# A change to a kernel

A Trainium2 kernel in Tile for eight cores. Each change is traced through the code before it is run; then its result is given, and at the end why.

## The inputs

From the reference program:

~~~python
D_MODEL = 1024
BATCH = 1
SEQ = 1024
DEPTH = 1
CHUNK = 64
Q_BLOCK = 2 * CHUNK
D_MIX = D_MODEL
ATTN_HEADS = 8
HEAD_DIM = 64
D_ATTN = ATTN_HEADS * HEAD_DIM
D_CONV = D_MIX - D_ATTN
CONV_WIDTH = 3
N_EXPERTS = 32
TOP_K = 4
D_EXPERT = D_MODEL
SWIGLU_LIMIT = 7.0
SWIGLU_ALPHA = 1.702
MOE_BLOCK = 128
N_MOD = 6
EPS = 1e-6
SPLITS = (D_ATTN, 2 * D_ATTN, 3 * D_ATTN, 3 * D_ATTN + ATTN_HEADS,
          3 * D_ATTN + ATTN_HEADS + D_CONV, 3 * D_ATTN + ATTN_HEADS + 2 * D_CONV)
D_IN_PROJ = 3 * D_ATTN + ATTN_HEADS + 3 * D_CONV
kernel_name = "hybrid_fox_shortconv_moe_adaln"
_drawn_inputs = setup_float32
def setup_float32(seed: int = 0) -> dict:
    key = jax.random.key(0)
    ks = jax.random.split(key, 20)
    L, D = DEPTH, D_MODEL
    nrm = jax.random.normal
    return {
        "x": nrm(ks[0], (BATCH, SEQ, D), jnp.float32),
        "c": nrm(ks[1], (BATCH, D), jnp.float32),
        "w_ada": nrm(ks[2], (L, D, N_MOD * D), jnp.float32) * (0.5 * D ** -0.5),
        "b_ada": nrm(ks[3], (L, N_MOD * D), jnp.float32) * 0.01,
        "norm1_w": 1.0 + 0.1 * nrm(ks[4], (L, D), jnp.float32),
        "w_in": nrm(ks[5], (L, D, D_IN_PROJ), jnp.float32) * D ** -0.5,
        "b_forget": 3.0 + 0.5 * nrm(ks[6], (L, ATTN_HEADS), jnp.float32),
        "q_norm_w": 1.0 + 0.1 * nrm(ks[7], (L, HEAD_DIM), jnp.float32),
        "k_norm_w": 1.0 + 0.1 * nrm(ks[8], (L, HEAD_DIM), jnp.float32),
        "conv_w": nrm(ks[9], (L, CONV_WIDTH, D_CONV), jnp.float32) * CONV_WIDTH ** -0.5,
        "attn_out_norm_w": 1.0 + 0.1 * nrm(ks[10], (L, D_ATTN), jnp.float32),
        "conv_out_norm_w": 1.0 + 0.1 * nrm(ks[11], (L, D_CONV), jnp.float32),
        "w_out": nrm(ks[12], (L, D_MIX, D), jnp.float32) * D_MIX ** -0.5,
        "norm2_w": 1.0 + 0.1 * nrm(ks[13], (L, D), jnp.float32),
        "w_router": nrm(ks[14], (L, D, N_EXPERTS), jnp.float32) * D ** -0.5,
        "b_router": nrm(ks[15], (L, N_EXPERTS), jnp.float32) * 0.01,
        "w_gate_up": nrm(ks[16], (L, N_EXPERTS, D, 2 * D_EXPERT), jnp.float32) * D ** -0.5,
        "b_gate_up": nrm(ks[17], (L, N_EXPERTS, 2 * D_EXPERT), jnp.float32) * 0.01,
        "w_down": nrm(ks[18], (L, N_EXPERTS, D_EXPERT, D), jnp.float32) * D_EXPERT ** -0.5,
        "b_down": nrm(ks[19], (L, N_EXPERTS, D), jnp.float32) * 0.01,
    }
def setup_float32(seed=0):
    import zlib
    import numpy as np
    out = dict(_drawn_inputs(seed))
    spreads = {}
    factors = {'b_ada': 3.027,
     'q_norm_w': 3.563,
     'k_norm_w': 3.945,
     'b_router': 6.101,
     'b_gate_up': 29.273,
     'b_down': 35.677}
    for name, (base, spread) in spreads.items():
        noise = np.random.default_rng([zlib.crc32(name.encode()), seed]).standard_normal(out[name].shape)
        drawn = base * np.exp(spread * noise) if base else spread * noise
        out[name] = __import__('jax').numpy.asarray(drawn.astype(out[name].dtype))
    for name, factor in factors.items():
        out[name] = (out[name] * factor).astype(out[name].dtype)
    return out
def setup_inputs():
    return {k: jnp.asarray(v).astype(jnp.bfloat16) for k, v in setup_float32(0).items()}
~~~

## The kernel

This version passes the check below. Parts that the changes do not touch are left out, as marked.

~~~python
from contextlib import ExitStack
import concourse.bass as bass
from concourse import dve_ops, mybir
from concourse.kernels.custom_comms.mesh import tile_mesh_allgather_device
from concourse.replica_groups import get_cc_xor_peer_info
BF = mybir.dt.bfloat16
F32 = mybir.dt.float32
I32 = mybir.dt.int32
ACTF = mybir.ActivationFunctionType
OP = mybir.AluOpType
AX = mybir.AxisListType
ET = mybir.EngineType
RG = [list(range(8))]
EPS = 1e-6
M8 = ("core_a", "core_b", "hbm")
NBK = 3
CH = 128 * NBK
NJ = 3
NB9 = NBK * NJ
def input_shard_spec():
    return {
        "w_ada": (None, None, M8),
        "b_ada": (None, M8),
        "b_forget": (None, M8),
        "conv_w": (None, None, M8),
        "w_gate_up": (None, M8, None, None),
        "b_gate_up": (None, M8, None),
        "w_down": (None, M8, None, None),
        "b_down": (None, M8, None),
    }
def kernel(tc, ins, outs):
    nc = tc.nc
    V, S, G, T = nc.vector, nc.scalar, nc.gpsimd, nc.tensor
# ... lines 34 to 36 left out
    def dep(a, b):
        tc.add_manual_dep(
            a.ins, b.ins.name,
            mybir.DependencyInfo(mybir.DependencyClass.Sync, mybir.DependencyReason.DATA),
            reason="throttle",
        )
    with es:
        es.enter_context(tc.manual_schedule())
        cp = es.enter_context(tc.sbuf_pool(name="const", bufs=1))
        wp = es.enter_context(tc.sbuf_pool(name="wts", bufs=1))
        pp = es.enter_context(tc.psum_pool(name="ps", bufs=1))
        dp = es.enter_context(tc.tile_pool(name="dr", bufs=1, space=bass.MemoryType.DRAM))
        def ps(name, shape=(128, 512), dt=F32, bufs=8):
            return pp.tile(list(shape), dt, name=name, tag="ps", bufs=bufs)
        hg = dp.tile([1024, 1024], BF, name="hg")
        acc = [dp.tile([1024 + CH, 512], BF, name=f"acc{c}") for c in range(2)]
        pW = tc.sbuf_pool(name="pW", bufs=1, side="right")
        pw = pW.__enter__()
        wout = pw.tile([128, 8, 1024], BF, name="wout")
        pO = tc.sbuf_pool(name="pO", bufs=1)
        po_ = pO.__enter__()
        xT = po_.tile([128, 8, 1024], BF, name="xT")
        wpj = po_.tile([128, 8, 392], BF, name="wpj")
        wps = po_.tile([128, 8, 392], BF, name="wps")
        pA = tc.sbuf_pool(name="pA", bufs=1)
        pa = pA.__enter__()
        wada = pa.tile([128, 8, 768], BF, name="wada")
        xt = []
        def xload(t):
            xt.append(pa.tile([128, 1024], BF, name=f"x{t}", tag="xt", bufs=5))
            nc.sync.dma_start(out=xt[t][:], in_=x[0, t * 128:(t + 1) * 128, :])
        c8 = cp.tile([8, 128], BF, name="c8")
        vA = cp.tile([14, 128], BF, name="vA")
        vB = cp.tile([16, 128], BF, name="vB")
        vC = cp.tile([96, 128], BF, name="vC")
        vD = cp.tile([2, 64], BF, name="vD")
        def rows(dst, src, eng=nc.scalar):
            return eng.dma_start(out=dst, in_=src.rearrange("o (k p) -> (o k) p", p=128))
        rows(c8[:], ins["c"][:, :])
# ... lines 76 to 87 left out
        def win_load(c0, off):
            nc.sync.dma_start(out=wpj[:, :, c0:c0 + 64], in_=win[:, :, bass.ds(pid * 64 + off, 64)])
# ... lines 90 to 93 left out
        ident = cp.tile([128, 128], BF, name="ident")
        G.memset(ident[:], 1.0)
        G.affine_select(out=ident[:], in_=ident[:], pattern=[[-1, 128]], compare_op=OP.is_equal, fill=0.0, base=0, channel_multiplier=1)
        ones = cp.tile([128, 128], BF, name="ones")
        V.memset(ones[:], 1.0)
        ones32 = cp.tile([128, 128], F32, name="ones32")
        V.memset(ones32[:], 1.0)
        u_inc = cp.tile([128, 128], F32, name="u_inc")
        G.memset(u_inc[:], 1.0)
        G.affine_select(out=u_inc[:], in_=u_inc[:], pattern=[[1, 128]], compare_op=OP.is_ge, fill=0.0, base=0, channel_multiplier=-1)
        mask_qk = cp.tile([128, 128], BF, name="mask_qk")
        G.memset(mask_qk[:], 0.0)
        G.affine_select(out=mask_qk[:], in_=mask_qk[:], pattern=[[-1, 128]], compare_op=OP.is_ge, fill=-30000.0, base=0, channel_multiplier=1)
        mask_kq = cp.tile([128, 128], BF, name="mask_kq")
        G.memset(mask_kq[:], 0.0)
        G.affine_select(out=mask_kq[:], in_=mask_kq[:], pattern=[[1, 128]], compare_op=OP.is_ge, fill=-30000.0, base=0, channel_multiplier=-1)
        def shift(base, name):
            m = cp.tile([128, 128], BF, name=name)
            G.memset(m[:], 1.0)
            G.affine_select(out=m[:], in_=m[:], pattern=[[-1, 128]], compare_op=OP.is_equal, fill=0.0, base=base, channel_multiplier=1)
            return m
# ... lines 115 to 118 left out
        u_str = cp.tile([128, 128], BF, name="u_str")
        V.tensor_tensor(u_str[:], u_inc[:], ident[:], OP.subtract)
        iota_q = cp.tile([128, 128], BF, name="iota_q")
        G.iota(iota_q[:], [[1, 128]], base=0, channel_multiplier=0, allow_small_or_imprecise_dtypes=True)
        iota_p = cp.tile([128, 1], F32, name="iota_p")
        G.iota(iota_p[:], [[0, 1]], base=0, channel_multiplier=1, allow_small_or_imprecise_dtypes=True)
        iota_9 = cp.tile([128, NB9], BF, name="iota_9")
        G.iota(iota_9[:], [[1, NB9]], base=0, channel_multiplier=0, allow_small_or_imprecise_dtypes=True)
        iota_r = cp.tile([128, 24], BF, name="iota_r")
        G.iota(iota_r[:], [[0, 3], [128, 8]], base=0, channel_multiplier=0, allow_small_or_imprecise_dtypes=True)
        segm = cp.tile([128, 4, 8], F32, name="segm")
        V.memset(segm[:], 1.0)
        V.memset(segm[:, :, 0:1], 0.0)
        v4 = cp.tile([128, 8], F32, name="v4")
        V.memset(v4[:], 3e38)
        qkw = cp.tile([66, 1], F32, name="qkw")
        V.memset(qkw[:], 1.0)
        dump = cp.tile([128, NB9], F32, name="dump")
# ... lines 137 to 139 left out
        def rsqrt_pair(d0, s0, d1, s1, scale):
            va = cp.tile([128, 2], F32, name="nv_p")
            aa = cp.tile([128, 2], F32, name="na_p")
# ... lines 143 to 152 left out
        def rsqrt(dst, src, n, scale):
            nt_n[0] += 1
            i = nt_n[0]
            v = cp.tile([128, n], F32, name=f"nv_{i}")
            a = cp.tile([128, n], F32, name=f"na_{i}")
# ... lines 158 to 166 left out
        def cols(src, n, m, name):
            p = ps("pvec", (128, 128), BF)
            T.transpose(p[0:m, 0:n], src, ident[0:n, 0:n])
            d = cp.tile([m, n], F32, name=name)
            V.tensor_copy(out=d[:], in_=p[0:m, 0:n])
            return d
        cpz = ps("pc", (128, 8), BF)
        T.transpose(cpz[:], c8[:], ident[0:8, 0:8])
        sil = cp.tile([128, 8], BF, name="sil")
        ce = cp.tile([128, 8], F32, name="ce")
# ... lines 177 to 186 left out
        modsh = cp.tile([128, 6], F32, name="modsh")
        V.tensor_tensor(modsh[:], mps[:], vtA[:, 8:14], OP.add)
        moda = cp.tile([128, 8, 6], F32, name="moda")
# ... lines 190 to 192 left out
        a1 = cp.tile([128, 8], F32, name="a1")
        a2 = cp.tile([128, 8], F32, name="a2")
        v16 = cp.tile([128, 56], BF, name="v16")
        ss = cp.tile([128, 8], F32, name="ss")
        rs = cp.tile([128, 8], F32, name="rs")
        def xstep(t):
            onv = t in (3, 6)
            junk = pa.tile([128, 1024], BF, name="junk", tag=f"junk{onv}", bufs=1)
# ... lines 201 to 214 left out
        V.tensor_copy(out=v16[:, 0:48], in_=mod)
        V.tensor_copy(out=v16[:, 48:56], in_=a2[:])
        for c0, off in ((193, 1544), (257, 2056), (321, 2568)):
            win_load(c0, off)
        bf_b = cp.tile([128, 1], BF, name="bf_b")
        cwb = cp.tile([128, 3, 64], BF, name="cwb")
        xown = pw.tile([128, 1024], BF, name="xown")
        brow = cp.tile([1, 32], BF, name="brow")
        wr = cp.tile([128, 8, 32], BF, name="wr")
# ... lines 224 to 230 left out
        def pf(dst, src):
            d = nc.sync.dma_start(out=dst, in_=src)
            if len(hist) >= depth[0]:
                dep(d, hist[-depth[0]])
            hist.append(d)
            if small:
                a, b = small.pop(0)
                nc.sync.dma_start(out=a, in_=b)
        def gsrc(e, k):
            return ins["w_gate_up"][0, e, k * 128:(k + 1) * 128, :]
        def dsrc(e, k):
            return ins["w_down"][0, e, k * 128:(k + 1) * 128, :]
        wgu, wdn = {}, {}
        def load_expert(e, wgu_only=False, wdn_only=False):
            if not wdn_only:
                g_ = wp.tile([128, 8, 2048], BF, name=f"wgu{e}", tag="wgu", bufs=2)
                wgu[e] = [g_[:, k, :] for k in range(8)]
                load_slabs(e, range(8), ())
            if not wgu_only:
                d_ = wp.tile([128, 8, 1024], BF, name=f"wdn{e}", tag="wdn", bufs=2)
                wdn[e] = [d_[:, k, :] for k in range(8)]
                load_slabs(e, (), range(2) if e == 1 else range(8))
        def load_slabs(e, gk, dk):
            for h in range(2):
                for k in gk:
                    hs = slice(h * 512, (h + 1) * 512)
                    pf(wgu[e][k].rearrange("p (g f) -> p g f", g=2)[:, :, hs], gsrc(e, k).rearrange("p (g f) -> p g f", g=2)[:, :, hs])
            for k in dk:
                pf(wdn[e][k][:, :], dsrc(e, k))
# ... lines 260 to 263 left out
        zt = pw.tile([128, 1024], BF, name="zt")
# ... lines 265 to 272 left out
        def bcast_mm(c0):
            out_ = []
            for h in range(2):
                p = ps("pb", (128, 4, 128))
                for k in range(4):
                    c = c0 + 4 * h + k
                    T.matmul(p[:, k, :], lhsT=v16[:, c:c + 1].broadcast_to([128, 128]), rhs=ident[:], start=True, stop=True, skip_group_check=True)
                out_.append(p)
            return out_
        def bcast(c0, o, eng):
            for h, p in enumerate(bcast_mm(c0)):
                eng(o[:, h * 512:(h + 1) * 512], p[:].rearrange("p a b -> p (a b)"))
        def vcopy(o, i):
            V.tensor_copy(out=o, in_=i)
        g1b = pw.tile([128, 1024], BF, name="g1b")
        a2b = pw.tile([128, 1024], BF, name="a2b")
        sh2b = pw.tile([128, 1024], BF, name="sh2b")
        def scale_w(c0, c1):
            for k in range(8):
                if k % 2:
                    S.activation(wps[:, k, c0:c1], wpj[:, k, c0:c1], ACTF.Copy, scale=a1[:, k:k + 1])
                else:
                    V.tensor_scalar(wps[:, k, c0:c1], wpj[:, k, c0:c1], a1[:, k:k + 1], None, OP.mult)
        bias = po_.tile([128, 385], F32, name="bias")
        def bias_mm(c0, c1):
            p = ps("pbias")
            for k in range(8):
                T.matmul(p[:, 0:c1 - c0], lhsT=v16[:, k:k + 1].broadcast_to([128, 128]), rhs=wpj[:, k, c0:c1], start=(k == 0), stop=(k == 7))
            S.copy(bias[:, c0:c1], p[:, 0:c1 - c0])
        qkv = po_.tile([128, 8, 193], F32, name="qkv")
        sq = po_.tile([128, 8, 128], BF, name="sq")
        ssq = cp.tile([128, 8, 2], F32, name="ssq")
        dmy = cp.tile([128, 1], F32, name="dmy")
        hp = [slice(2 * i, 2 * i + 2) for i in range(4)]
        def proj(hh):
            pv = ps("pv", (128, 2, 256))
            for t in range(2):
                tt = 2 * hh + t
                for k in range(8):
                    T.matmul(pv[:, t, 0:193], lhsT=xT[:, k, tt * 128:(tt + 1) * 128], rhs=wps[:, k, 0:193], start=(k == 0), stop=(k == 7), skip_group_check=True)
            return pv
        def proj_evac(hh, pv):
            for t in range(2):
                tt = 2 * hh + t
                V.scalar_tensor_tensor(qkv[:, tt, :], pv[:, t, 0:193], rs[:, tt:tt + 1], bias[:, 0:193], OP.mult, OP.add)
            S.activation(sq[:, hp[hh], :], qkv[:, hp[hh], 0:128], ACTF.Square)
        def sq_sum(hh):
            V.tensor_reduce(ssq[:, hp[hh], :].rearrange("p a b -> p (a b)"), sq[:, hp[hh], :].rearrange("p a (g d) -> p (a g) d", d=64), AX.X, OP.add)
# ... lines 321 to 342 left out
        pA.__exit__(None, None, None)
        pB = tc.sbuf_pool(name="pB", bufs=1)
        pb = pB.__enter__()
        zf = cp.tile([128, 8], F32, name="zf")
        lf = cp.tile([128, 8], F32, name="lf")
        bf32 = cp.tile([128, 1], F32, name="bf32")
        V.tensor_copy(out=bf32[:], in_=bf_b[:])
        V.tensor_scalar(zf[:], qkv[:, :, 192], bf32[:], -1.0, OP.add, OP.mult)
        S.activation(lf[:], zf[:], ACTF.Softplus)
        sq_sum(3)
        rq = cp.tile([128, 8, 2], F32, name="rq")
        rsqrt(rq[:].rearrange("p a b -> p (a b)"), ssq[:].rearrange("p a b -> p (a b)"), 16, 1.0 / 64)
        qtok = pb.tile([128, 8, 68], BF, name="qtok")
        ktok = pb.tile([128, 8, 68], BF, name="ktok")
        vaug = pb.tile([128, 8, 65], BF, name="vaug")
# ... lines 358 to 360 left out
        G.tensor_copy(out=vaug[:, :, 0:64], in_=qkv[:, :, 128:192])
# ... lines 362 to 364 left out
        lfp = cp.tile([128, 8], F32, name="lfp")
# ... lines 366 to 368 left out
        ncum = cp.tile([128, 8], F32, name="ncum")
        kaug = pb.tile([68, 1024], BF, name="kaug")
        qaug = pb.tile([68, 1024], BF, name="qaug")
        cv = pb.tile([128, 8, 192], BF, name="cv")
        def conv_proj(hh):
            pv = ps("pc2", (128, 2, 256))
            for t in range(2):
                tt = 2 * hh + t
                for k in range(8):
                    T.matmul(pv[:, t, 0:192], lhsT=xT[:, k, tt * 128:(tt + 1) * 128], rhs=wps[:, k, 193:385], start=(k == 0), stop=(k == 7), skip_group_check=True)
            for t in range(2):
                tt = 2 * hh + t
                S.activation(cv[:, tt, :], pv[:, t, 0:192], ACTF.Copy, scale=rs[:, tt:tt + 1])
        conv_proj(0)
        conv_proj(1)
        conv_proj(2)
        conv_proj(3)
        S.activation(dmy[:], lf[:, 0:1], ACTF.Exp)
        pq = ps("pq", (128, 8, 128), BF)
        for t in range(8):
            T.transpose(pq[0:66, t, :], qtok[:, t, 0:66], ident[:])
        pcum = ps("pcum", (128, 8))
        T.matmul(pcum[:], lhsT=u_inc[:], rhs=lf[:], start=True, stop=False)
        T.matmul(pcum[:], lhsT=ones32[:], rhs=lfp[:], start=False, stop=True)
        V.tensor_copy(out=ncum[:], in_=pcum[:])
        V.tensor_copy(out=ktok[:, :, 64], in_=ncum[:])
        V.tensor_tensor(ktok[:, :, 65], ncum[:], ktok[:, :, 64], OP.subtract)
        pqf = pq[0:66].rearrange("p a b -> p (a b)")
        V.tensor_scalar(qaug[0:66, 0:512], pqf[:, 0:512], qkw[:], None, OP.mult)
        S.activation(qaug[0:66, 512:1024], pqf[:, 512:1024], ACTF.Copy, scale=qkw[:])
        pk = ps("pk", (128, 8, 128), BF)
        pkf = pk[0:68].rearrange("p a b -> p (a b)")
        for t in range(8):
            T.transpose(pk[0:68, t, :], ktok[:, t, :], ident[:])
        S.copy(kaug[:, 512:1024], pkf[:, 512:1024])
        V.tensor_copy(out=kaug[:, 0:512], in_=pkf[:, 0:512])
        zc = pb.tile([128, 8, 64], BF, name="zc")
        zw = [pb.tile([128, 8, 64], BF, name=f"zw{j}") for j in range(3)]
        def conv_elem():
            G.tensor_tensor(cv[:, :, 64:192], cv[:, :, 64:192], bias[:, 257:385].unsqueeze(1).broadcast_to([128, 8, 128]), OP.add)
            G.tensor_tensor(zc[:], cv[:, :, 64:128], cv[:, :, 128:192], OP.mult)
            for j in range(3):
                G.tensor_tensor(zw[j][:], zc[:], cwb[:, j:j + 1, :].broadcast_to([128, 8, 64]), OP.mult)
            G.tensor_tensor(cv[:, :, 0:64], cv[:, :, 0:64], bias[:, 193:257].unsqueeze(1).broadcast_to([128, 8, 64]), OP.add)
        wr2 = cp.tile([128, 8, 32], BF, name="wr2")
        rbias = cp.tile([128, 32], F32, name="rbias")
        bu1 = cp.tile([128, 64], F32, name="bu1")
        def router_bias():
            prb = ps("prb", (128, 32))
            for k in range(8):
                T.matmul(prb[:], lhsT=v16[:, 24 + k:25 + k].broadcast_to([128, 128]), rhs=wr[:, k, :], start=(k == 0), stop=False)
            T.matmul(prb[:], lhsT=ones[0:1, :], rhs=brow[:], start=False, stop=True)
            S.copy(rbias[:], prb[:])
            G.tensor_tensor(wr2[:], wr[:], a2[:].unsqueeze(2).broadcast_to([128, 8, 32]), OP.mult)
        def wout_scale(eng, kr):
            for k in kr:
                eng.tensor_tensor(wout[:, k, :], wout[:, k, :], g1b[:], OP.mult)
        def warm(n, w=512):
            pw_ = ps("pwarm")
            for _ in range(n):
                T.matmul(pw_[:, 0:w], lhsT=ones[:], rhs=g1b[:, 0:w], start=True, stop=True)
        m2 = cp.tile([128, 4, 2], F32, name="m2")
        mx = cp.tile([128, 8], F32, name="mx")
        ptA = pb.tile([128, 2688], BF, name="ptA")
        pt = [ptA[:, 0:1024], ptA[:, 1024:1920], ptA[:, 1920:2688]] + [pb.tile([128, 1024 - 128 * j], BF, name=f"pt{j}")[:] for j in range(3, 8)]
        send = pb.tile([128, 8, 64], BF, name="send")
        sendc = pb.tile([128, 8, 64], BF, name="sendc")
        rec = pw.tile([128, 8, 64], BF, name="rec")
        recc = pw.tile([128, 8, 64], BF, name="recc")
        def pass1(i):
            for c in range(i // 4 + 1):
                w = min(512, (i + 1) * 128 - c * 512)
                diag = (i // 4) == c
                p = ps("ps1")
                T.matmul(p[:, 0:w], lhsT=qaug[0:66, i * 128:(i + 1) * 128], rhs=kaug[0:66, c * 512:c * 512 + w], start=True, stop=not diag, skip_group_check=True)
                if diag:
                    T.matmul(p[:, w - 128:w], lhsT=ident[:], rhs=mask_qk[:], start=False, stop=True, skip_group_check=True)
                V.tensor_reduce(mx[:, i:i + 1] if i < 4 else m2[:, i - 4, c:c + 1], p[:, 0:w], AX.X, OP.max)
        def mkdiag(c):
            hs = slice(4 * c, 4 * c + 4)
            if c:
                V.tensor_reduce(mx[:, hs], m2[:], AX.X, OP.max)
            V.tensor_scalar(qtok[:, hs, 66], mx[:, hs], -1.0, None, OP.mult)
            V.scalar_tensor_tensor(qtok[:, hs, 67], mx[:, hs], -1.0, qtok[:, hs, 66], OP.mult, OP.subtract)
            p = ps("pmt", (128, 4, 128), BF)
            for t in range(4):
                T.transpose(p[0:4, t, :], qtok[:, 4 * c + t, 64:68], ident[:])
            V.tensor_copy(out=qaug[64:68, c * 512:(c + 1) * 512], in_=p[0:4].rearrange("p a b -> p (a b)"))
        def pass2(c):
            for j in range(8):
                q0 = max(j * 128, c * 512)
                q1 = (c + 1) * 512
                if q0 >= q1:
# ... lines 462 to 464 left out
                diag = q0 == j * 128
                T.matmul(p[:, 0:w], lhsT=kaug[:, j * 128:(j + 1) * 128], rhs=qaug[:, q0:q1], start=True, stop=not diag, skip_group_check=True)
                if diag:
                    T.matmul(p[:, 0:128], lhsT=ident[:], rhs=mask_kq[:], start=False, stop=True, skip_group_check=True)
                S.activation(pt[j][:, q0 - 128 * j:q1 - 128 * j], p[:, 0:w], ACTF.Exp)
        def pvmm(c):
            po = ps("po", (128, 4, 128))
            for t in range(4):
                i = 4 * c + t
                for j in range(i + 1):
                    T.matmul(po[:, t, 0:65], lhsT=pt[j][:, (i - j) * 128:(i - j + 1) * 128], rhs=vaug[:, j, :], start=(j == 0), stop=(j == i), skip_group_check=True)
            return po
        def pv_out(c, po):
            rl = cp.tile([128, 4], F32, name="rl", tag="rl", bufs=2)
            V.reciprocal(rl[:], po[:, :, 64])
            V.tensor_tensor(send[:, 4 * c:4 * c + 4, :], po[:, :, 0:64], rl[:].unsqueeze(2).broadcast_to([128, 4, 64]), OP.mult)
        wout_scale(G, (4, 5, 6))
        with tc.collective(replica_groups=RG, shared_outs=[rec[:], recc[:]], sems=2) as cc:
            def a2a(q, dst, src):
                inc = cc.remote_dma_broadcast_einops(dst[:], src[:], remote_sem=cc.sems[q], rearrange="R P S F -> S P R F")
                cc.wait_inc(cc.sems[q], inc, acquire=[dst[:]])
# ... lines 486 to 500 left out
            py = ps("py", (128, 8, 64))
            T.matmul(py[:], lhsT=ident[:], rhs=zw[2][:], start=True, stop=False, skip_group_check=True)
            T.matmul(py[:], lhsT=sh1m[:], rhs=zw[1][:], start=False, stop=False, skip_group_check=True)
            T.matmul(py[:], lhsT=sh2m[:], rhs=zw[0][:], start=False, stop=False, skip_group_check=True)
            T.matmul(py[:, 1:8, :], lhsT=xs1m[:], rhs=zw[1][:, 0:7, :], start=False, stop=False, skip_group_check=True)
            T.matmul(py[:, 1:8, :], lhsT=xs2m[:], rhs=zw[0][:, 0:7, :], start=False, stop=True, skip_group_check=True)
            V.tensor_tensor(sendc[:], py[:], cv[:, :, 0:64], OP.mult)
            a2a(0, recc, sendc)
# ... lines 509 to 516 left out
        g2s = cp.tile([128, 8], F32, name="g2s")
        bdg = cp.tile([128, 32], F32, name="bdg")
        V.tensor_scalar(g2s[:], v16[:, 40:48], 1.0 / 1.702, None, OP.mult)
        for e in range(4):
            V.tensor_tensor(bdg[:, 8 * e:8 * e + 8], vtC[:, 64 + 8 * e:72 + 8 * e], v16[:, 40:48], OP.mult)
        bcast(48, a2b, S.copy)
        pB.__exit__(None, None, None)
        pO.__exit__(None, None, None)
        pL3 = es.enter_context(tc.sbuf_pool(name="pL3", bufs=1, reuse_waits="tile"))
        wgu[2] = [pL3.tile([128, 2048], BF, name=f"wgu2_{k}")[:] for k in range(8)]
        pP = tc.sbuf_pool(name="post", bufs=1)
        pp_ = pP.__enter__()
        x1 = pp_.tile([128, 1024], F32, name="x1")
        s3 = cp.tile([128, 2], F32, name="s3")
        x1b = cp.tile([128, 1024], BF, name="x1b")
        j2 = pp_.tile([128, 8, 64], BF, name="j2")
        j3 = pp_.tile([128, 1024], BF, name="j3")
        mxT = pp_.tile([128, 8, 128], BF, name="mxT")
        h2T = pp_.tile([128, 8, 128], BF, name="h2T")
        r2 = [cp.tile([128, 1], F32, name=f"r2{a}") for a in range(2)]
        ss2 = [cp.tile([128, 1], F32, name=f"ss2{a}") for a in range(2)]
        pbl = bcast_mm(24)
        def turn_in(src):
            pmx = ps("pmx", (128, 4, 128), BF)
            for b in range(4):
                T.transpose(pmx[:, b, :], src[:].rearrange("p a b -> p (a b)")[:, 128 * b:128 * b + 128], ident[:])
            return pmx
        def project(a, h):
            p = ps(f"pw{a}{h}")
            for k in range(4):
                T.matmul(p[:], lhsT=mxT[:, 4 * a + k, :], rhs=wout[:, 4 * a + k, h * 512:(h + 1) * 512], start=(k == 0), stop=(k == 3))
            return p
        wrec = cp.tile([128, 8, 16], F32, name="wrec")
        cB = tc.collective(replica_groups=RG, shared_outs=[wrec[:], hg[:]], sems=2)
        cc = cB.__enter__()
        h2 = pp_.tile([128, 1024], BF, name="h2")
        h2f = [pp_.tile([128, 512], F32, name=f"h2f{h}") for h in range(2)]
        pm1 = turn_in(recc)
        warm(9)
        S.activation(j2[:], recc[:], ACTF.Square, accum_out=ss2[1][:])
        pm0 = turn_in(rec)
        S.activation(j2[:], rec[:], ACTF.Square, accum_out=ss2[0][:])
        for i, p in enumerate(pbl):
            S.copy(sh2b[:, i * 512:(i + 1) * 512], p[:].rearrange("p a b -> p (a b)"))
# ... lines 561 to 567 left out
        for h in range(2):
            hs = slice(h * 512, (h + 1) * 512)
            pwc, pwa = pws[h]
            V.scalar_tensor_tensor(x1[:, hs], pwc[:], r2[1][:], xown[:, hs], OP.mult, OP.add)
            V.scalar_tensor_tensor(x1b[:, hs], pwa[:], r2[0][:], x1[:, hs], OP.mult, OP.add)
            S.activation(j3[:, hs], x1b[:, hs], ACTF.Square, accum_out=s3[:, h:h + 1])
            G.tensor_tensor(h2f[h][:], x1b[:, hs], a2b[:, hs], OP.mult)
            p = ps("ph", (128, 4, 128), BF)
            for k in range(4):
                T.transpose(p[:, k, :], x1b[:, (4 * h + k) * 128:(4 * h + k + 1) * 128], ident[:])
            ph.append(p)
        V.tensor_copy(out=h2T[:, 0:4, :], in_=ph[0][:])
        S.copy(h2T[:, 4:8, :], ph[1][:])
        s3s = cp.tile([128, 1], F32, name="s3s")
        V.tensor_tensor(s3s[:], s3[:, 0:1], s3[:, 1:2], OP.add)
        r3 = cp.tile([128, 1], F32, name="r3")
# ... lines 584 to 587 left out
        lg = cp.tile([128, 32], F32, name="lg")
        V.scalar_tensor_tensor(lg[:], plg[:], r3[:], rbias[:], OP.mult, OP.add)
        v8 = cp.tile([128, 8], F32, name="v8")
        V.max(v8[:], lg[:])
        V.tensor_copy(out=v4[:, 0:4], in_=v8[:, 0:4])
        nv1 = cp.tile([128, 1], F32, name="nv1")
        V.tensor_scalar(nv1[:], v8[:, 0:1], -1.0, None, OP.mult)
        lgr = cp.tile([128, 32], F32, name="lgr")
        V.match_replace(lgr[:], v4[:], lg[:], 3e38)
        wsend = cp.tile([128, 8, 16], F32, name="wsend")
        msk = cp.tile([128, 32], BF, name="msk")
        S.activation(h2f[1][:], h2f[1][:], ACTF.Copy, scale=r3[:])
        G.tensor_tensor(h2[:, 512:1024], h2f[1][:], sh2b[:, 512:1024], OP.add)
        V.tensor_scalar(msk[:], lgr[:], 1e38, None, OP.is_ge)
        ex = cp.tile([128, 32], F32, name="ex")
        S.activation(ex[:], lg[:], ACTF.Exp, bias=nv1[:])
        S.activation(dmy[:], ex[:, 0:1], ACTF.Silu)
        ppl = ps("ppl", (128, 2, 32))
        T.matmul(ppl[:, 0, :], lhsT=u_str[:], rhs=msk[:], start=True, stop=True, skip_group_check=True)
        T.matmul(ppl[:, 1, :], lhsT=ones[:], rhs=msk[:], start=True, stop=True, skip_group_check=True)
        wsum = cp.tile([128, 1], F32, name="wsum")
        exm = cp.tile([128, 32], F32, name="exm")
        V.scalar_tensor_tensor(exm[:], ex[:], 1.0, msk[:], OP.mult, OP.mult, accum_out=wsum[:])
        V.tensor_copy(out=wsend[:, :, 4:8], in_=msk[:].rearrange("p (s e) -> p s e", e=4))
        V.reciprocal(wsum[:], wsum[:])
        V.tensor_copy(out=wsend[:, :, 8:12], in_=ppl[:, 0, :].rearrange("p (s e) -> p s e", e=4))
        V.tensor_copy(out=wsend[:, :, 12:16], in_=ppl[:, 1, :].rearrange("p (s e) -> p s e", e=4))
# ... lines 615 to 622 left out
        pW.__exit__(None, None, None)
        pL = es.enter_context(tc.sbuf_pool(name="pL", bufs=1, side="right", reuse_waits="tile"))
        mp = es.enter_context(tc.sbuf_pool(name="moe", bufs=1, reuse_waits="tile"))
        wdn[2] = [pL.tile([128, 1024], BF, name=f"wdn2_{k}")[:] for k in range(8)]
        tot = cp.tile([128, 4, 8], F32, name="tot")
        V.tensor_copy(out=tot[:], in_=wrec[:, :, 12:16].rearrange("p r e -> p e r"))
        inc = cp.tile([128, 4, 8], F32, name="inc")
        V.tensor_tensor_scan(inc[:].rearrange("p a b -> p (a b)"), segm[:].rearrange("p a b -> p (a b)"), tot[:].rearrange("p a b -> p (a b)"), 0.0, OP.mult, OP.add)
        pos = cp.tile([128, 4, 8], F32, name="pos")
        qf = cp.tile([128, 4, 8], BF, name="qf")
        bf = cp.tile([128, 4, 8], F32, name="bfk")
        bi = cp.tile([128, 4, 8], I32, name="bi")
        bfb = cp.tile([128, 4, 8], BF, name="bfb")
        whi = cp.tile([128, 4, 8], BF, name="whi")
        wlo = cp.tile([128, 4, 8], BF, name="wlo")
        wkv = wrec[:, :, 0:4].rearrange("p r e -> p e r")
        V.tensor_copy(out=whi[:], in_=wkv)
# ... lines 640 to 643 left out
        V.tensor_copy(out=bf[:], in_=bi[:])
# ... lines 645 to 647 left out
        cnt = cp.tile([128, 5 + 4 * NJ], F32, name="cnt")
        cnti = cp.tile([128, 5 + 4 * NJ], I32, name="cnti")
        def counts():
            V.tensor_copy(out=cnt[:, 0:4], in_=inc[:, :, 7])
            for j in range(NJ):
                V.tensor_scalar(cnt[:, 4 + 4 * j:8 + 4 * j], cnt[:, 0:4], -float(CH * j), 1.0, OP.add, OP.max)
            V.tensor_reduce(cnt[:, 4 + 4 * NJ:], cnt[:, 0:4], AX.X, OP.max)
            V.tensor_scalar(cnt[:, 4:4 + 4 * NJ], cnt[:, 4:4 + 4 * NJ], float(CH), None, OP.min)
            V.tensor_copy(out=cnti[:], in_=cnt[:])
        gidx, sidx, roww = {}, {}, {}
        def tables(es_, between=None):
            n, e0 = len(es_), es_[0]
            ohs = []
            vals = mp.tile([128, n * 8, 5, NB9], BF, name="vals", tag=f"vals{n}", bufs=1)
            ev = slice(e0, e0 + n)
            def flat(t):
                return t[:, ev, :].rearrange("p a b -> p (a b)").unsqueeze(2).broadcast_to([128, n * 8, NB9])
            asel = vals[:, :, 4, :]
            V.tensor_tensor(asel, iota_9[:].unsqueeze(1).broadcast_to([128, n * 8, NB9]), flat(bfb), OP.is_equal)
            for e in es_:
                oh = mp.tile([128, 8, 128], BF, name="oh", tag="yr" if n == 1 else "oh", bufs=3)
                V.tensor_tensor(oh[:], iota_q[:].unsqueeze(1).broadcast_to([128, 8, 128]), qf[:, e, :].unsqueeze(2).broadcast_to([128, 8, 128]), OP.is_equal)
                ohs.append(oh)
            V.tensor_scalar(vals[:, :, 0, :], asel, iota_p[:], None, OP.mult)
            V.tensor_tensor(vals[:, :, 1, :], asel, iota_r[:, 0:n * 8].unsqueeze(2).broadcast_to([128, n * 8, NB9]), OP.mult)
            for v, srcv in ((2, whi), (3, wlo)):
                V.tensor_tensor(vals[:, :, v, :], asel, flat(srcv), OP.mult)
            if between:
                between()
            pidx = ps("pidx", (128, n, 5 * NB9))
            for q in range(n):
                for r in range(8):
                    T.matmul(pidx[:, q, :], lhsT=ohs[q][:, r, :], rhs=vals[:, 8 * q + r, :, :].rearrange("p a b -> p (a b)"), start=(r == 0), stop=(r == 7), skip_group_check=True)
            return pidx
        def tables_out(es_, pidx, sfx=""):
            n = len(es_)
            tb = mp.tile([128, n, 5, NB9], F32, name="tb", tag=f"tb{n}", bufs=1)
            V.tensor_copy(out=tb[:].rearrange("p a b c -> p a (b c)"), in_=pidx[:])
            tok = cp.tile([128, n, NB9], F32, name=f"tok{es_[0]}{sfx}")
            V.tensor_tensor(tok[:], tb[:, :, 0, :], tb[:, :, 1, :], OP.add)
            sf = cp.tile([128, n, NB9], F32, name=f"sf{es_[0]}{sfx}")
            V.tensor_scalar(sf[:], tb[:, :, 4, :], -1.0, 1.0, OP.mult, OP.add)
            gi = cp.tile([128, n, NB9], I32, name=f"gidx{es_[0]}{sfx}")
            V.tensor_copy(out=gi[:], in_=tok[:])
            rw = cp.tile([128, n, NB9], F32, name=f"roww{es_[0]}{sfx}")
            V.tensor_tensor(rw[:], tb[:, :, 2, :], tb[:, :, 3, :], OP.add)
            V.tensor_tensor(sf[:], sf[:], dump[:].unsqueeze(1).broadcast_to([128, n, NB9]), OP.mult)
            si = cp.tile([128, n, NB9], I32, name=f"sidx{es_[0]}{sfx}")
            V.tensor_tensor(si[:], sf[:], tok[:], OP.add)
            for q, e in enumerate(es_):
                gidx[e], sidx[e], roww[e] = gi[:, q, :], si[:, q, :], rw[:, q, :]
        XTb = [mp.tile([128, 8, CH], BF, name="XT")] * 2
        act = mp.tile([128, 8, CH], BF, name="act")
        yT = mp.tile([128, 8, CH], BF, name="yT")
        sb = [mp.tile([128, CH], BF, name=f"sb{i}") for i in range(3)]
        ub = [mp.tile([128, CH], BF, name=f"ub{i}") for i in range(3)]
        bc1024 = nc.gpsimd.to_reg(1023)
        bcacc = nc.gpsimd.to_reg(1023 + CH)
        gins = {}
        def gather(e, j):
            xgs = []
            for b in range(NBK):
                i = NBK * j + b
                xg = mp.tile([128, 1024], BF, name="xg", tag="xg" if j == 0 else "yr", bufs=3)
                gins[b] = G.indirect_dma_start(out=xg[:], out_offset=None, in_=hg[:], in_offset=bass.IndirectOffsetOnAxis(ap=gidx[e][:, i:i + 1], axis=0), bounds_check=bc1024, oob_is_err=False)
                xgs.append(xg)
            return xgs
        def spread(e, xgs, br, act_only=False):
            XT = XTb[e % 2]
            for b in br:
                p = ps("pxg", (128, 8, 128), BF)
                for k in range(8):
                    T.transpose(p[:, k, :], xgs[b][:, k * 128:(k + 1) * 128], ident[:])
                if b == 1 and not act_only:
                    V.tensor_copy(out=XT[:, :, b * 128:(b + 1) * 128], in_=p[:])
                elif b == 2 and act_only:
                    S.copy(XT[:, 0:4, b * 128:(b + 1) * 128], p[:, 0:4, :])
                    V.tensor_copy(out=XT[:, 4:8, b * 128:(b + 1) * 128], in_=p[:, 4:8, :])
                else:
                    S.copy(XT[:, :, b * 128:(b + 1) * 128], p[:])
        def regs(e, j):
            shp = []
            for eng, E in ((T, ET.PE), (S, ET.Activation), (V, ET.DVE)):
                ci = 4 + 4 * j + e
                v = nc.values_load(cnti[0:1, ci:ci + 1], engines=[E], min_val=1, max_val=CH, skip_runtime_bounds_check_because="the counts are clamped to 1..CH before they are stored")
                r = eng.shape_register(4 * j + e)
                eng.move_shape([r], [[(1, v)]])
                shp.append(r)
            return shp
        def gateup(e, shp, hr):
            rp, ra, rv = shp
            XT = XTb[e % 2]
            for h in hr:
                pg_ = ps("pgate")
                pu_ = ps("pup")
                for k in range(8):
                    T.matmul(pg_[:, 0:CH].shape_from_register(rp), lhsT=wgu[e][k][:, h * 128:(h + 1) * 128], rhs=XT[:, k, :].shape_from_register(rp), start=(k == 0), stop=(k == 7))
                for k in range(8):
                    T.matmul(pu_[:, 0:CH].shape_from_register(rp), lhsT=wgu[e][k][:, 1024 + h * 128:1024 + (h + 1) * 128], rhs=XT[:, k, :].shape_from_register(rp), start=(k == 0), stop=(k == 7))
                s_ = sb[h % 3]
                u_ = ub[h % 3]
                gc = 16 * e + h
                V.tensor_scalar(s_[:].shape_from_register(rv), pg_[:, 0:CH].shape_from_register(rv), vtC[:, gc:gc + 1], 7.0, OP.add, OP.min)
                S.activation(s_[:].shape_from_register(ra), s_[:].shape_from_register(ra), ACTF.Silu, scale=1.702)
                V.tensor_scalar(u_[:].shape_from_register(rv), pu_[:, 0:CH].shape_from_register(rv), bu1[:, gc + 8:gc + 9], -6.0, OP.add, OP.max)
                V.tensor_scalar(u_[:].shape_from_register(rv), u_[:].shape_from_register(rv), 8.0, None, OP.min)
                if h:
                    glu(h - 1, rv)
            glu(hr[-1], rv)
        def glu(h, rv):
            V.custom_op(dve_ops.TENSOR_MUL_SAT, out=act[:, h, :].shape_from_register(rv), in0=ub[h % 3][:].shape_from_register(rv), in1=sb[h % 3][:].shape_from_register(rv), s0=3e38, s1=-3e38)
        def down(e, shp, dr):
            rp, ra, rv = shp
            for d in dr:
                p = ps("pdn")
                for h in range(8):
                    T.matmul(p[:, 0:CH].shape_from_register(rp), lhsT=wdn[e][h][:, d * 128:(d + 1) * 128], rhs=act[:, h, :].shape_from_register(rp), start=(h == 0), stop=(h == 7))
                bd = 8 * e + d
                S.activation(yT[:, d, :].shape_from_register(ra), p[:, 0:CH].shape_from_register(ra), ACTF.Identity, bias=bdg[:, bd:bd + 1], scale=g2s[:, d:d + 1])
        def warm_x(n):
            pw_ = ps("pwarm")
            for _ in range(n):
                T.matmul(pw_[:], lhsT=ident[:], rhs=x1b[:, 0:512], start=True, stop=True)
        last = {0: [], 1: []}
        tick = cp.tile([1, 1], F32, name="tick")
        def scatter(e, j, cr, rows=None):
            now = {c: [] for c in cr}
            n = 4 * len(cr)
            pt = [None] * NBK
            def turn(b, ds_):
                if pt[b] is None:
                    pt[b] = ps("pyt", (128, 8, 128), BF)
                for d in ds_:
                    T.transpose(pt[b][:, d, :], yT[:, 4 * cr[0] + d, b * 128:(b + 1) * 128], ident[:])
            if rows is not None:
                for b in range(NBK):
                    turn(b, range(n - 1))
            for b in range(NBK):
                i = NBK * j + b
                turn(b, range(n) if rows is None else (n - 1,))
                p = pt[b]
                yr = rows[:, b, :] if rows is not None else mp.tile([128, 1024], BF, name="yr", tag="yr", bufs=3)
                pf_ = p[:].rearrange("p a b -> p (a b)")[:, 0:n * 128]
                if b == 1:
                    S.activation(yr[:, 0:n * 128], pf_, ACTF.Copy, scale=roww[e][:, i:i + 1])
                else:
                    V.tensor_scalar(yr[:, 0:n * 128], pf_, roww[e][:, i:i + 1], None, OP.mult)
                for q, c in enumerate(cr):
                    d_ = G.indirect_dma_start(out=acc[c][:], out_offset=bass.IndirectOffsetOnAxis(ap=sidx[e][:, i:i + 1], axis=0), in_=yr[:, q * 512:(q + 1) * 512], in_offset=None, bounds_check=bcacc, oob_is_err=True, compute_op=OP.add)
                    for o in last[c]:
                        dep(d_, o)
                    if j == 0:
                        for o in now[c]:
                            tc.declare_no_dep(d_.ins, o.ins, reason="the blocks of one expert hold different tokens, and empty slots have rows of their own")
                        now[c].append(d_)
                if len(cr) == 1:
                    m_ = G.memset(tick[:], 0.0)
            if j == 0:
                last.update(now)
        counts()
        shp = regs(0, 0)
        p0 = tables((0,))
        tables_out((0,), p0)
        def more(e, j):
            xo = gather(e, j)
            spread(e, xo, range(NBK))
            shj = regs(e, j)
            gateup(e, shj, range(8))
            down(e, shj, range(8))
            scatter(e, j, (0, 1))
        def refill(e):
            for k in range(8):
                G.dma_start(out=wgu[0][k], in_=gsrc(e, k))
                G.dma_start(out=wdn[0][k], in_=dsrc(e, k))
        own = dict(wgu), dict(wdn), dict(gidx), dict(sidx), dict(roww)
        eng5 = [ET.PE, ET.Activation, ET.DVE, ET.Pool]
        cmax = nc.values_load(cnti[0:1, 4 + 4 * NJ:5 + 4 * NJ], engines=eng5, min_val=0, max_val=1024, skip_runtime_bounds_check_because="a count of the 1024 tokens")
        with tc.If(cmax > CH):
            G.memset(yT[:], 0.0)
            for e in range(4):
                ctot = nc.values_load(cnti[0:1, e:e + 1], engines=eng5, min_val=0, max_val=1024, skip_runtime_bounds_check_because="a count of the 1024 tokens")
                with tc.If(ctot > CH):
                    if e:
                        refill(e)
                        wgu[e], wdn[e] = wgu[0], wdn[0]
                        tables_out((e,), tables((e,)), "o")
                    more(e, 1)
                    with tc.If(ctot > 2 * CH):
                        more(e, 2)
            refill(0)
        wgu, wdn, gidx, sidx, roww = own
        xgs = gather(0, 0)
        load_slabs(1, (), (2,))
        dep(hist[-1], gins[0])
        load_slabs(1, (), range(3, 8))
        load_slabs(2, range(8), range(8))
        G.memset(yT[:], 0.0)
        def first():
            spread(0, xgs, (0, 1, 2), True)
        p1 = tables((1, 2, 3), first)
        tables_out((1, 2, 3), p1)
        xgs = gather(1, 0)
        for e in range(3):
            gateup(e, shp, range(8))
            if e == 0:
                load_expert(3, wgu_only=True)
            spread(e + 1, xgs, (0, 1))
            down(e, shp, range(8))
            if e == 0:
                load_expert(3, wdn_only=True)
            spread(e + 1, xgs, (2,))
            shp = regs(e + 1, 0)
            if e < 2:
                xgs = gather(e + 2, 0)
            scatter(e, 0, (0, 1))
        pf4 = wp.tile([128, 16384], BF, name="pf4", tag="wgu", bufs=2)
        FP = [(256 * q, 256) for q in range(4)]
        part = [pf4[:, 8 * a:8 * (a + w)].rearrange("p (r f) -> p r f", f=w) for a, w in FP]
        fin = [pf4[:, 8192 + 8 * a:8192 + 8 * (a + w)].rearrange("p (r f) -> p r f", f=w) for a, w in FP]
        G.memset(pf4[:, 8192:], 0.0)
        ob = mp.tile([128, 1024], BF, name="ob", tag="xg", bufs=3)
        with tc.collective(replica_groups=RG, shared_outs=[pf4[:]], sems=8) as cc:
            def exchange(c, qs):
                m_ = G.memset(tick[:], 0.0)
                for o in last[c]:
                    dep(m_, o)
                for q in qs:
                    a, w = FP[q]
                    inc = cc.remote_dma_broadcast_einops(part[q], acc[c][0:1024, a % 512:a % 512 + w], remote_sem=cc.sems[q], rearrange="R (S p) f -> S p R f")
                    cc.wait_inc(cc.sems[q], inc, acquire=[part[q]])
            def total(q):
                a, w = FP[q]
                p = ps("pcmb")
                T.matmul(p[:, 0:w], lhsT=ident[:], rhs=x1b[:, a:a + w], start=True, stop=False)
                for r in range(8):
                    T.matmul(p[:, 0:w], lhsT=ident[:], rhs=part[q][:, r, :], start=False, stop=(r == 7))
                (vcopy, S.copy)[q % 2](ob[:, a:a + w], p[:, 0:w])
                (vcopy, S.copy)[1 - q % 2](fin[q][:, 0, :], p[:, 0:w])
            def to_first(send, recv):
                for arm in tc.SwitchCoreId([ET.Pool], n=128):
                    rank = arm.logical % 8
                    if rank:
                        a, w = FP[send]
                        to = get_cc_xor_peer_info(arm.logical, rank)
                        cc.remote_dma(fin[send][:, rank, :], ob[:, a:a + w], remote_sem=cc.sems[4 + send], pid=to.peer_pid, routing_id=to.peer_routing_id, dma_engine_mask=to.peer_dma_mask)
                    else:
                        inc = sum(bin(get_cc_xor_peer_info(arm.logical + r, r).peer_dma_mask).count("1") for r in range(1, 8))
                        for q in recv:
                            cc.wait_inc(cc.sems[4 + q], inc, acquire=[fin[q][:, 1:8, :]])
            def store(q):
                a, w = FP[q]
                with tc.If(pid == 0):
                    nc.sync.dma_start(out=out[0][:, a:a + w].rearrange("(r p) f -> p r f", p=128), in_=fin[q])
            gateup(3, shp, range(8))
            zz = wp.tile([128, 16384], BF, name="zz", tag="wgu", bufs=2)
            rows = [zz[:, 1536 * c:1536 * (c + 1)].rearrange("p (b f) -> p b f", f=512) for c in range(2)]
            down(3, shp, range(0, 5))
            scatter(3, 0, (0,), rows[0])
            exchange(0, (0, 1))
            down(3, shp, range(5, 8))
            scatter(3, 0, (1,), rows[1])
            exchange(1, (2, 3))
            warm_x(6)
            total(0)
            to_first(0, ())
            total(1)
            to_first(1, (0, 1))
            store(0)
            store(1)
            warm_x(4)
            total(2)
            to_first(2, (2,))
            store(2)
            total(3)
            to_first(3, (3,))
            store(3)
~~~

## The check

Each version is built for the chip and then run in the instruction-level simulator with its race detector on. The run must end, and the outputs must be finite and agree with the reference within bounds. A version can fail by a data race, a semaphore race, a deadlock, NaN or inf, wrong values, a read of memory that it has not written, or a refusal by the build. The simulator fills memory that was never written with NaN and refuses most reads of bytes that still belong to an earlier tile. Tile gives a tile its slot at its first write; tiles of one tag take their slots in the order in which the code first writes them, while other ready work may be reordered; a deadlock over slots is found when the kernel is built. The race detector takes semaphore waits and drains, with what follows from them, as order. Queue order serves between TensorE's matmuls and transposes, except in the row-tile case below; on another engine it does not order a compute instruction's write after an earlier compute instruction's read, whatever the distance. It also counts as data races, when nothing orders them, two engines on one PSUM bank and 32-partition quadrant, reads included; two matmuls from different row tiles of one tiling mode into one bank and quadrant; and two Pool instructions in which different Q7 cores both read or both write the same 16 partitions, the cores being counted from each operand's start partition. A wait on an engine's compute instruction covers its earlier compute instructions. Most reads of SBUF or PSUM bytes last written under another tensor's name are refused, padding included.

## Change 1, to the kernel above

~~~diff
--- before.py
+++ after.py
@@ -770,23 +770,15 @@
                 T.matmul(pw_[:], lhsT=ident[:], rhs=x1b[:, 0:512], start=True, stop=True)
         last = {0: [], 1: []}
         tick = cp.tile([1, 1], F32, name="tick")
-        def scatter(e, j, cr, rows=None):
+        def scatter(e, j, cr):
             now = {c: [] for c in cr}
             n = 4 * len(cr)
-            pt = [None] * NBK
-            def turn(b, ds_):
-                if pt[b] is None:
-                    pt[b] = ps("pyt", (128, 8, 128), BF)
-                for d in ds_:
-                    T.transpose(pt[b][:, d, :], yT[:, 4 * cr[0] + d, b * 128:(b + 1) * 128], ident[:])
-            if rows is not None:
-                for b in range(NBK):
-                    turn(b, range(n - 1))
             for b in range(NBK):
                 i = NBK * j + b
-                turn(b, range(n) if rows is None else (n - 1,))
-                p = pt[b]
-                yr = rows[:, b, :] if rows is not None else mp.tile([128, 1024], BF, name="yr", tag="yr", bufs=3)
+                p = ps("pyt", (128, 8, 128), BF)
+                for d in range(n):
+                    T.transpose(p[:, d, :], yT[:, 4 * cr[0] + d, b * 128:(b + 1) * 128], ident[:])
+                yr = mp.tile([128, 1024], BF, name="yr", tag="yr", bufs=3)
                 pf_ = p[:].rearrange("p a b -> p (a b)")[:, 0:n * 128]
                 if b == 1:
                     S.activation(yr[:, 0:n * 128], pf_, ACTF.Copy, scale=roww[e][:, i:i + 1])
@@ -800,8 +792,6 @@
                         for o in now[c]:
                             tc.declare_no_dep(d_.ins, o.ins, reason="the blocks of one expert hold different tokens, and empty slots have rows of their own")
                         now[c].append(d_)
-                if len(cr) == 1:
-                    m_ = G.memset(tick[:], 0.0)
             if j == 0:
                 last.update(now)
         counts()
@@ -846,6 +836,12 @@
             spread(0, xgs, (0, 1, 2), True)
         p1 = tables((1, 2, 3), first)
         tables_out((1, 2, 3), p1)
+        cb = cp.tile([128, NBK], F32, name="cb")
+        cbi = cp.tile([128, NBK], I32, name="cbi")
+        for b in range(NBK):
+            V.tensor_scalar(cb[:, b:b + 1], cnt[:, 3:4], -128.0 * b, 1.0, OP.add, OP.max)
+        V.tensor_scalar(cb[:], cb[:], 128.0, None, OP.min)
+        V.tensor_copy(out=cbi[:], in_=cb[:])
         xgs = gather(1, 0)
         for e in range(3):
             gateup(e, shp, range(8))
@@ -898,14 +894,61 @@
                 a, w = FP[q]
                 with tc.If(pid == 0):
                     nc.sync.dma_start(out=out[0][:, a:a + w].rearrange("(r p) f -> p r f", p=128), in_=fin[q])
+            bsh = []
+            for b in range(NBK):
+                for eng, E in ((T, ET.PE), (S, ET.Activation)):
+                    v = nc.values_load(cbi[0:1, b:b + 1], engines=[E], min_val=1, max_val=128, skip_runtime_bounds_check_because="the counts are clamped to 1..128 before they are stored")
+                    r = eng.shape_register(4 * NJ + b)
+                    eng.move_shape([r], [[(1, v)]])
+                    bsh.append(r)
             gateup(3, shp, range(8))
             zz = wp.tile([128, 16384], BF, name="zz", tag="wgu", bufs=2)
-            rows = [zz[:, 1536 * c:1536 * (c + 1)].rearrange("p (b f) -> p b f", f=512) for c in range(2)]
-            down(3, shp, range(0, 5))
-            scatter(3, 0, (0,), rows[0])
-            exchange(0, (0, 1))
-            down(3, shp, range(5, 8))
-            scatter(3, 0, (1,), rows[1])
+            rows = [zz[:, 512 * NBK * c:512 * NBK * (c + 1)].rearrange("p (b f) -> p b f", f=512) for c in range(2)]
+            pys, pds, now = {}, {}, {0: [], 1: []}
+            def turn(c, b, ds_):
+                if (c, b) not in pys:
+                    pys[c, b] = ps("pyt", (128, 4, 128), BF)
+                for d in ds_:
+                    T.transpose(pys[c, b][:, d - 4 * c, :], yT[:, d, b * 128:(b + 1) * 128], ident[:])
+            def drop(c, b):
+                V.tensor_scalar(rows[c][:, b, :], pys[c, b][:].rearrange("p a b -> p (a b)"), roww[3][:, b:b + 1], None, OP.mult)
+                d_ = G.indirect_dma_start(out=acc[c][:], out_offset=bass.IndirectOffsetOnAxis(ap=sidx[3][:, b:b + 1], axis=0), in_=rows[c][:, b, :], in_offset=None, bounds_check=bcacc, oob_is_err=True, compute_op=OP.add)
+                for o in last[c]:
+                    dep(d_, o)
+                for o in now[c]:
+                    tc.declare_no_dep(d_.ins, o.ins, reason="the blocks of one expert hold different tokens, and empty slots have rows of their own")
+                now[c].append(d_)
+                G.memset(tick[:], 0.0)
+            def down_block(b, ds_):
+                rp, ra = bsh[2 * b:2 * b + 2]
+                bs = slice(b * 128, (b + 1) * 128)
+                if b not in pds:
+                    pds[b] = ps("pdn", (128, 4, 128))
+                for d in ds_:
+                    p = pds[b][:, d - 4, :]
+                    for h in range(8):
+                        T.matmul(p.shape_from_register(rp), lhsT=wdn[3][h][:, d * 128:(d + 1) * 128], rhs=act[:, h, bs].shape_from_register(rp), start=(h == 0), stop=(h == 7), skip_group_check=True)
+                    S.activation(yT[:, d, bs].shape_from_register(ra), p.shape_from_register(ra), ACTF.Identity, bias=bdg[:, 24 + d:25 + d], scale=g2s[:, d:d + 1])
+            down(3, shp, range(0, 4))
+            for b in range(NBK):
+                turn(0, b, (0, 1, 2))
+            down_block(0, (4,))
+            for b in range(NBK):
+                turn(0, b, (3,))
+                drop(0, b)
+            down_block(0, (5, 6, 7))
+            for b in range(1, NBK):
+                down_block(b, (4,))
+                turn(1, b - 1, (4, 5, 6, 7))
+                drop(1, b - 1)
+                if b == 1:
+                    last[0] = now[0]
+                    exchange(0, (0, 1))
+                down_block(b, (5, 6, 7))
+            turn(1, NBK - 1, (4, 5, 6))
+            turn(1, NBK - 1, (7,))
+            drop(1, NBK - 1)
+            last[1] = now[1]
             exchange(1, (2, 3))
             warm_x(6)
             total(0)
~~~

### Trace

1. Hunks in order.
 - `scatter` loses `rows`, the early `turn` calls and `G.memset(tick[:], 0.0)` for a single half. `pyt` and `yr` stay per block.
 - After `tables_out((1, 2, 3), p1)`: new `cb` (F32) and `cbi` (I32), `[128, 3]` in `cp`, made from `cnt[:, 3:4]`.
 - In the last collective: six register loads, `shape_register(4 * NJ + b)` = 12, 13, 14 on T and S.
 - `rows` keeps its layout: 512 * 3 = 1536, the old constant.
 - New `turn`, `drop`, `down_block`. Tiles `pyt` `(128, 4, 128)` BF and `pds[b]` `(128, 4, 128)` F32 under tag `ps`. `act`, `yT`, `acc`, `tick` are touched.
 - The tail order is rewritten: d = 0..3 by `down`, d = 4..7 by block.

2. `scatter` without `rows`. The remaining calls are `scatter(e, j, (0, 1))` with n = 8. The old path with `rows is None` did `turn(b, range(n))` and took `yr` from tag `yr`, as the new lines do. The tick memset was guarded by `len(cr) == 1`, false in both remaining calls. `drop` issues its own tick memset. Nothing is lost.

3. `cb` and `cbi`. `cnt[:, 0:4]` is written in `counts()` from `inc[:, :, 7]`, the total of the core's expert over eight ranks, before this point. For b = 0, 1, 2 the column is max(n3 - 128b, 1), then min with 128. With n3 = 300: 128, 128, 44. With n3 = 130: 128, 2, 1 (the third is clamped up from -126). With n3 = 100: 100, 1, 1. All three columns are written before the `min` and the copy to `cbi`. The loads read `cbi[0:1, b:b + 1]`, written under that name. Values lie in 1..128, as declared.

4. Registers. `regs` uses `4*j + e`, at most 11 for j = 2, e = 3. Indices 12..14 do not clash. `bsh` gets T, S per block, so `bsh[2*b:2*b + 2]` is (T, S) of block b. The Trainium skill does not state how many shape registers an engine has, so no refusal can be derived from these lines.

5. PSUM in `down_block`. `pds[b]` is 4 * 128 * 4 = 2048 bytes, one bank. Each d opens with `start=(h == 0)` and closes at h = 7 before the next d on the same queue. Does the second d's start harm the first? The Trainium skill's PSUM page says that `first_mm` clears bits over the bank and quadrants, not data; the group for d = 4 has finished, so its sum stays. ScalarE reads columns of d = 4 while TensorE would write d = 5 in the same bank: both are accesses to one tile, and Tile orders same-bank pairs of two engines within a tensor. ScalarE reads exactly the width that the matmul wrote, as `rp` and `ra` hold the same count. Closed.

6. Slots of tag `ps`, eight of them. Writing order: four `pdn` of `down(3, shp, range(0, 4))`, then `pyt` (0,0), (0,1), (0,2), then `pds[0]`. The first writes of (0,0..2) and `pds[0]` need four slots, and the four `pdn` are released by their activations. Then `pds[1]`, `pyt` (1,0), `pds[2]`, (1,1), (1,2). `pds[1]` takes a slot from an evacuated `pdn`. No tile waits on a later one: `drop(0, b)` needs only d = 3 of the same tile, and `pds[0]` is finished by the later `down_block(0, (5, 6, 7))` without a new slot. No cycle appears.

7. `zz` and the drops. `zz` takes the `wgu[3]` slot at the first `rows` write, after `gateup(3, ...)` in code order. `drop(c, b)` writes all 512 columns of `rows[c][:, b, :]` on V before the DMA reads them. The operand is one PSUM tensor with an SBUF pointer scalar, output BF in SBUF: legal. `drop(0, 0)` needs `yT` d = 0..3 only; all are written by `down` or by the earlier memset. `drop(1, b)` needs d = 4..7, written by `down_block(b, (4,))` and `(5, 6, 7)` before `turn(1, b)`, for b = 0, 1, 2.

8. Accumulation order. Each `d_` depends on all of `last[c]`, the DMAs of expert 2. Within `now[c]` the three blocks are declared independent and hold different tokens. `last[0] = now[0]` holds three DMAs when `exchange(0, (0, 1))` runs at b = 1, and `exchange` adds `dep(m_, o)` for each. `last[1]` likewise precedes `exchange(1, (2, 3))`. Closed.

9. The moved read of `act`. Old: `rhs=act[:, h, :].shape_from_register(rp)` with `rp` = min(n3, 384), the same register set that `glu` used to write `act[:, h, :]`. New: `rhs=act[:, h, bs].shape_from_register(rp)` with bs = 0:128, 128:256, 256:384 and a count of at least 1. Does a write always cover column 256? `glu` for expert e writes columns 0..n_e - 1, with n_e cut to 1..384. With n3 = 130, block 2 reads `act[:, h, 256:257]`, which expert 3 did not write. Only an expert 0..2 of the same core with n_e > 256 could have left a value there.

10. Is `act` cleared elsewhere? `act = mp.tile([128, 8, CH], BF, name="act")` is followed by `G.memset(yT[:], 0.0)` on `yT` only. `TENSOR_MUL_SAT` in `glu` is the only writer of `act`, and no lines are left out after its allocation. `more` writes `act` too, but again with clamped counts: j = 1 covers n_e - 384, and only under `cmax > CH`.

11. Do the inputs give such a core? 1024 tokens times `TOP_K` 4 make 4096 assignments over 32 experts, 128 on average, 512 per core of four experts. At most 15 experts can exceed 256. For column 256 to be written everywhere, each of eight cores would need one expert above 256. The bias and shift spread the counts, but that pattern is very unlikely. On any core where all four counts are at most 256, block 2 reads column 256 unwritten; where all are at most 128, column 128 too.

12. What lies in those bytes? `mp` is opened after `pO` and `pB` were closed, with `reuse_waits="tile"`, so `act` may lie over bytes of earlier tiles; otherwise they are unwritten. Either way the matmul reads bytes not written under the name `act`. Zero weights in `roww` come only later, in `drop`, and do not undo that read.

13. Weighing. Counts, banks, slots and DMA order close. The fault is the clamp to 1 combined with a block offset into `act`: the read at `down_block(2, (4,))`, or at block 1 on a lightly loaded core, precedes any effect on outputs. It does not depend on the schedule, only on the counts. NaN reaching a checked value is the second possibility, less likely to be met first. The forecast is a refused read of unwritten or foreign bytes.

Verdict before the run: it reads memory that it has not written, or goes out of bounds (chance of passing: 6 in 100).

### Result

The version read memory that it had not written, or went out of bounds.

~~~text
concourse.bass_interp.WorkerFailure: Worker process crashed during simulation: 2 (exit code 1), 3 (exit code 1), 4 (exit code 1), 5 (exit code 1), 6 (exit code 1), 7 (exit code 1), 8 (exit code 1)
Worker 2 raised RuntimeError: Attempt to read data for sbuf tensor act_1248 (id: 181) accessed memory that's potentially conflicting with
- j3_1047 (line 533, id: 135)
(The other workers' errors are in this exception's `raised`, and on stderr.)
~~~

## Trying a fix

Steps 9, 10 and 12 found this fault: on worker 2, `act_1248` (id 181) is read in columns that `glu` never wrote, over bytes of `j3_1047` (line 533, id 135). The repair must give every column of `act` that `down_block` reads a finite value under its own name before `down_block`.

~~~diff
--- before.py
+++ after.py
@@ -833,4 +833,5 @@
         load_slabs(2, range(8), range(8))
         G.memset(yT[:], 0.0)
+        G.memset(act[:], 0.0)
         def first():
             spread(0, xgs, (0, 1, 2), True)
~~~

The memset writes all 384 columns before expert 0, so a clamped block reads zeros or an earlier expert's finite values, and `roww` is zero for those slots. It sits after the overflow branch, beside the clear of `yT`, and before every later `glu`; Tile orders the accesses. It adds one Pool write and no space. The remaining risk is a race or wrong sum in the new tail, which the early stop hid; steps 5 to 8 found none. Chance of passing: 86 in 100.

The patched version passed the check.

The run confirms that the refused read is gone and that the check found no second fault in the new tail; the patched version was not run on a chip. The patch cures the fault and keeps the whole change. It adds order: `gather(1, 0)` queues on Pool behind the memset, and the first `glu` of expert 0 waits for it. By the code the same line could stand right after the allocation of `act`; that version was not run.

## Why change 1 failed

The rule that decides: in the simulator, a matmul's read under a shape register may cover only columns last written under that tile's name. `glu` and `down_block` take their counts from different registers, and the second set is clamped to at least 1 per block, so an empty block still reads one column.

In the kernel before the change, `down(3, ...)` read `act` under a register that held the same count as the one `glu` wrote with, so read and write widths agreed.

On a chip the stale column would reach only a `yT` column of an empty slot. Its `roww` is zero and its `sidx` points at a dump row, past the 1024 rows that `exchange` sends, so by the code the result stays unharmed, even with NaN there. The lines that fill `dump` are left out; that its rows lie past the 1024 is inferred from the size of `acc` and from the reason given to `declare_no_dep`, "empty slots have rows of their own".

The trace in hindsight. Step 9 decided it, and step 12 foresaw bytes of an earlier tile. The patched version passed, which agrees with steps 5 to 8 on banks, slots and DMA order.

Step 11 holds in its arithmetic: 4096 / 257 gives 15.9, so "At most 15 experts can exceed 256" stands, and so does "each of eight cores would need one expert above 256". The "very unlikely" there was a guess about counts; the error printed for worker 2 shows that the pattern did not occur.

To carry over. When a read is split into blocks whose counts are clamped to at least 1, check for an empty block that its one clamped column was written under that tile's name, since the writer's own count may stop before it.
